# A change to a kernel

A Trainium2 kernel in raw Bass. Each change is traced through the code before it is run; then its result is given, and at the end why.

## The inputs

From the reference program:

~~~python
D_MODEL = 1024
BATCH = 1
SEQ = 512
DEPTH = 2
DEC_BATCH = 8
DEC_SEQ = 8
PAST_LEN = 4096
PAGE_SIZE = 128
N_A_LAYERS = DEPTH // 2
N_B_LAYERS = DEPTH - N_A_LAYERS
D_RNN = D_MODEL
RG_BLOCKS = 8
RG_BLOCK_W = D_RNN // RG_BLOCKS
CONV_W = 4
RG_C = 8.0
HEAD_DIM = 64
N_HEADS = D_MODEL // HEAD_DIM
N_KV_HEADS = 4
GROUP = N_HEADS // N_KV_HEADS
WINDOW = 128
ROPE_THETA = 10000.0
N_KEYS = 128
N_EXPERTS = N_KEYS * N_KEYS
PEER_HEADS = 8
PEER_TOPK = 16
D_KEY = 256
PEER_CHUNK = 128
EPS = 1e-6
kernel_name = 'yoco_rglru_swa_sink_peer_step'
_drawn_inputs = setup_inputs
def setup_inputs(seed: int = 0) -> dict:
    key = jax.random.key(seed)
    ks = jax.random.split(key, 32)
    f32 = jnp.float32
    def nrm(k, shape, scale):
        return jax.random.normal(k, shape, f32) * scale
    def gain(k, shape):
        return 1.0 + 0.02 * jax.random.normal(k, shape, f32)
    na, nb = N_A_LAYERS, N_B_LAYERS
    a0 = jax.random.uniform(ks[10], (na, D_RNN), f32, 0.9, 0.999)
    return {
        'x_prompt': nrm(ks[0], (BATCH, SEQ, D_MODEL), 1.0),
        'x_sample': nrm(ks[1], (DEC_BATCH, DEC_SEQ, D_MODEL), 1.0),
        'state_conv': nrm(ks[2], (na, DEC_BATCH, CONV_W - 1, D_RNN), 1.0),
        'state_h': nrm(ks[3], (na, DEC_BATCH, D_RNN), 0.5),
        'cache_k': nrm(ks[4], (DEC_BATCH, WINDOW, N_KV_HEADS, HEAD_DIM), 1.0),
        'cache_v': nrm(ks[5], (DEC_BATCH, WINDOW, N_KV_HEADS, HEAD_DIM), 1.0),
        'rg_norm': gain(ks[6], (na, D_MODEL)),
        'rg_w_in': nrm(ks[7], (na, D_MODEL, 2 * D_RNN), D_MODEL ** -0.5),
        'rg_conv_w': nrm(ks[8], (na, CONV_W, D_RNN), CONV_W ** -0.5),
        'rg_conv_b': nrm(ks[9], (na, D_RNN), 0.02),
        'rg_wa': nrm(ks[11], (na, RG_BLOCKS, RG_BLOCK_W, RG_BLOCK_W), RG_BLOCK_W ** -0.5),
        'rg_ba': nrm(ks[12], (na, D_RNN), 0.02),
        'rg_wx': nrm(ks[13], (na, RG_BLOCKS, RG_BLOCK_W, RG_BLOCK_W), RG_BLOCK_W ** -0.5),
        'rg_bx': nrm(ks[14], (na, D_RNN), 0.02),
        'rg_lambda': jnp.log(a0) - jnp.log1p(-a0),
        'rg_w_out': nrm(ks[15], (na, D_RNN, D_MODEL), D_RNN ** -0.5),
        'kv_norm': gain(ks[16], (D_MODEL,)),
        'w_kv': nrm(ks[17], (D_MODEL, 2 * N_KV_HEADS * HEAD_DIM), D_MODEL ** -0.5),
        'attn_norm': gain(ks[18], (nb, D_MODEL)),
        'w_q': nrm(ks[19], (nb, D_MODEL, N_HEADS * HEAD_DIM), D_MODEL ** -0.5),
        'sinks': nrm(ks[20], (nb, N_HEADS), 1.0),
        'w_o': nrm(ks[21], (nb, N_HEADS * HEAD_DIM, D_MODEL), (N_HEADS * HEAD_DIM) ** -0.5),
        'ffn_norm': gain(ks[22], (DEPTH, D_MODEL)),
        'peer_wq': nrm(ks[23], (DEPTH, D_MODEL, PEER_HEADS * D_KEY), D_MODEL ** -0.5),
        'peer_subkeys': nrm(ks[24], (DEPTH, 2, N_KEYS, D_KEY // 2), (D_KEY // 2) ** -0.5),
        'peer_u': nrm(ks[25], (DEPTH, N_EXPERTS, D_MODEL), D_MODEL ** -0.5),
        'peer_v': nrm(ks[26], (DEPTH, N_EXPERTS, D_MODEL), 0.1),
        'final_norm': gain(ks[27], (D_MODEL,)),
    }
def setup_inputs(seed=0):
    import zlib
    import numpy as np
    out = dict(_drawn_inputs(seed))
    spreads = {}
    factors = {'rg_ba': 8.0,
     'rg_bx': 7.859,
     'kv_norm': 2.856,
     'attn_norm': 8.0,
     'sinks': 12.006,
     'ffn_norm': 5.47,
     'final_norm': 9.624}
    for name, (base, spread) in spreads.items():
        noise = np.random.default_rng([zlib.crc32(name.encode()), seed]).standard_normal(out[name].shape)
        drawn = base * np.exp(spread * noise) if base else spread * noise
        out[name] = __import__('jax').numpy.asarray(drawn.astype(out[name].dtype))
    for name, factor in factors.items():
        out[name] = (out[name] * factor).astype(out[name].dtype)
    return out
~~~

## The kernel

This version passes the check below. Parts that the changes do not touch are left out, as marked.

~~~python
from contextlib import ExitStack
import concourse.bass as bass
from concourse import mybir
F32 = mybir.dt.float32
F32R = mybir.dt.float32r
U32 = mybir.dt.uint32
ALU = mybir.AluOpType
ACT = mybir.ActivationFunctionType
X = mybir.AxisListType.X
P = 128
D = 1024
NC = D // P
TP, NB, TS = 512, 8, 8
# ... lines 14 to 20 stand in the diff
WIN = 128
NQB = TP // WIN
PH, TOPK = 8, 16
# ... lines 24 to 31 stand in the diff
C_SIN = C_COS + T
# ... lines 33 to 42 left out
P_SINK = P_H0 + NC * NB
# ... lines 44 to 54 left out
class Chain:
    def __init__(self, eng, sem):
        self.eng, self.sem, self.n = eng, sem, 0
    def did(self, ins):
        ins.then_inc(self.sem, 1)
        self.n += 1
# ... lines 61 to 67 stand in the diff
        sems = {}
        def sem(name):
            if name not in sems:
                sems[name] = ctx.enter_context(nc.semaphore(name))
# ... lines 72 to 86 stand in the diff
            xpreS = sb("xpreS", [P, NC, NB, TS + CW - 1], st=st)
# ... lines 88 to 90 left out
            dec = sb("dec", [P, NC, T], st=st)
# ... lines 92 to 130 stand in the diff
            qS = sb("qS", [HD, NB, NH, TS], st=st)
# ... lines 132 to 144 left out
        def halves(lo):
            return ps[:, lo:lo + 2, 0:H2]
        def two(ap):
# ... lines 148 to 153 stand in the diff
            spq.dma_start(xT[:, :, :], xin).then_inc(sem("x_loaded"), 16)
            spq.dma_start(cst[:, :], consts).then_inc(sem("consts_loaded"), 16)
            spq.dma_start(prm[:, :], params).then_inc(sem("consts_loaded"), 16)
            def load_weights(lo, hi):
                for w in range(lo, hi):
# ... lines 159 to 191 stand in the diff
                return ap[bass.ds(n, 1)].rearrange("o p n -> (o p) n")
            def gates_of(l, g):
                src = gate_dram[l].rearrange("b p (g n) -> p b g n", n=2 * GB)
                if isinstance(g, int):
                    return src[:, :, g]
                return src[:, :, bass.ds(g, 1)].rearrange("p b o n -> p b (o n)")
            load_weights(0, W_PQ0)
            spq.wait_ge(sem("pre_copied"), NC)
            spq.wait_ge(sem("d_free"), D_A)
            spq.dma_start(convP, xpre[:, :, TP:TP + CW - 1]).then_inc(sem("states_out"), 16)
            spq.dma_start(convS, xpreS[:, :, :, TS:TS + CW - 1].rearrange("p c b k -> p (c b) k")
                          ).then_inc(sem("states_out"), 16)
# ... lines 204 to 211 stand in the diff
            spq.dma_start(vc_sb[:, :, :], vc).then_inc(sem("vc_loaded"), 16)
            load_weights(W_K, W_Q)
            spq.wait_ge(sem("v_ready"), 1)
            spq.dma_start(vNewP, vtok[:, NQB - 1]).then_inc(sem("out_done"), 16)
            spq.dma_start(vNewS, vtok[0:NB * TS, NQB]).then_inc(sem("out_done"), 16)
            for b in range(NB):
                spq.dma_start(vnew[:, b], vtok[b * TS:(b + 1) * TS, NQB]).then_inc(sem("vnew_loaded"), 16)
# ... lines 219 to 226 stand in the diff
            spq.wait_ge(sem("out_done"), 16 * 4)
        @block.gpsimd
        def _(pool):
            pool.memset(ones[:, :], 1.0).then_inc(sem("ones_ready"), 1)
            pool.memset(xpre[:, :, 0:CW - 1], 0.0).then_inc(sem("pad_ready"), 1)
            pool.dma_start(xpreS[:, :, :, 0:CW - 1].rearrange("p c b k -> p (c b) k"), stconv
# ... lines 233 to 238 stand in the diff
            chain = Chain(act, sem("act_chain"))
            def square(s):
                act.wait_ge(sem("x_ready" if s else "x_loaded"), s if s else 16)
                if s:
                    act.wait_ge(sem("tile_done"), (0, D_PQ0, D_K, D_PQ1, D_N)[s])
                for c in range(NC):
                    act.activation(xn[:, c], xT[:, c], ACT.Square).then_inc(sem("sq_ready"), 1)
                act.wait_ge(sem("ms_ready"), s + 1)
# ... lines 247 to 254 stand in the diff
                act.wait_ge(sem("consts_loaded"), 32)
                act.activation(sp[:, 0], prm[:, P_LAM:P_LAM + NC], ACT.Exp, scale=-1.0
# ... lines 257 to 266 left out
                for f in range(NC):
# ... lines 268 to 273 left out
                    act.activation(xpreS[:, f, :, CW - 1:],
                                   ps[:, b + 1, TP - H2:H2].rearrange("p (b s) -> p b s", b=NB),
                                   ACT.Copy).then_inc(sem("d_free"), 1)
                for k, (d0, dst, bias) in enumerate(((D_A, rg, P_BA), (D_X, ig, P_BX))):
                    for f in range(NC):
                        act.wait_ge(sem("tile_done"), d0 + f + 1)
                        act.activation(two(dst[:, f]), halves(dbank(d0 + f)), ACT.Sigmoid,
                                       bias=prm[:, bias + f:bias + f + 1]).then_inc(sem("d_free"), 1)
# ... lines 282 to 292 left out
                    act.activation(rg[:, f], rg[:, f], ACT.Sqrt).then_inc(sem("mult_ready"), 1)
# ... lines 294 to 363 stand in the diff
                    act.wait_ge(sem("tile_done"), d + 1)
# ... lines 365 to 371 left out
            def attention():
# ... lines 373 to 378 left out
                for u in range(NQB * NKV):
# ... lines 380 to 385 left out
                    act.activation(prT[:, :, :].rearrange("p (b j) k -> p b (j k)", b=2), ps[:, 2:4, :],
                                   ACT.Copy).then_inc(sem("prT_ready"), 1)
# ... lines 388 to 392 left out
                act.activation(pssN[:, :, :].rearrange("p (b j) k -> p b (j k)", b=2), ps[0:TS, 6:8, :],
                               ACT.Copy).then_inc(sem("pssT_ready"), 1)
            rg_lru()
            for l, d0 in ((0, D_PQ0), (1, D_PQ1)):
                if l == 1:
# ... lines 398 to 408 stand in the diff
# ... lines 409 to 421 left out
            def add_residual(d0):
                for f in range(NC):
                    dve.wait_ge(sem("tile_done"), d0 + f + 1)
                    dve.tensor_tensor(two(xT[:, f]), two(xT[:, f]), halves(dbank(d0 + f)), ALU.add
                                      ).then_inc(sem("d_free"), 1)
            def rg_lru():
# ... lines 428 to 494 left out
                for f in range(NC):
                    dve.tensor_tensor(xn[:, f], rg[:, f], gate[:, f], ALU.mult).then_inc(sem("hg_ready"), 1)
# ... lines 497 to 503 stand in the diff
                    for j in range(2 * PH):
                        chain.did(dve.max(sv[:, j, 0:8], sc[:, j]))
# ... lines 506 to 554 left out
                    for a in range(2):
                        chain.did(dve.tensor_tensor(
# ... lines 557 to 562 stand in the diff
                    dve.wait_ge(sem(f"ex_out{l}"), t + 1)
                    chain.did(dve.tensor_reduce(exs[:, 0], ex[:, :, :], X, ALU.add))
                    chain.settle()
                    chain.did(dve.reciprocal(exs[:, 1], exs[:, 0]))
                    chain.settle()
# ... lines 568 to 574 stand in the diff
                dve.wait_ge(sem(f"slot_ready{l}"), TT)
                def batch(it, first):
                    for q in range(4):
                        if not first:
                            dve.wait_ge(sem(f"g_done{l}"), it * 4 + (q - 3))
                        for i in range(4):
                            k = 4 * q + i
                            def col(a):
                                if isinstance(it, int):
                                    return slotT[:, a, it * 16 + k:it * 16 + k + 1]
                                return slotT[:, a, bass.ds(it * 16 + k, 1)]
                            dve.tensor_scalar(hotA[:, k], iota, col(0), None, ALU.is_equal)
                            ins = dve.tensor_scalar(hotB[:, k], iota, col(1), col(2), ALU.is_equal, ALU.mult)
                        ins.then_inc(sem(f"hot{l}"), 1)
                batch(0, True)
                with dve.Fori(1, T // 16) as it:
                    batch(it, False)
            def split_x(l):
                for c in range(NC):
# ... lines 594 to 649 stand in the diff
                for f in range(n):
                    d = d0 + f
# ... lines 652 to 661 left out
            def attention():
# ... lines 663 to 675 left out
                for n in range(NQB):
                    for kv in range(NKV):
# ... lines 678 to 694 left out
                        sk = prm[:, P_SINK + kv * GRP:P_SINK + (kv + 1) * GRP]
# ... lines 696 to 742 left out
                for g in range(GRP):
                    e = g % 2
                    for bb in range(2):
                        ins = dve.tensor_copy(
                            ob[e * HD:(e + 1) * HD, :, TP:T].rearrange("p (k c) (b s) -> p c b k s", k=NKV, b=NB)
                            [:, g // 2, 4 * bb:4 * bb + 4],
                            ps[0:HD, bb, :].rearrange("p (b k g s) -> p g b k s", b=4, k=NKV, g=GRP)[:, g])
                        if g < GRP - 1 or bb == 0:
                            chain.did(ins)
# ... lines 752 to 758 stand in the diff
                if l == 1:
# ... lines 760 to 769 stand in the diff
        def _(pe):
# ... lines 771 to 790 left out
            def rg_gates():
                for w, d0 in ((W_A, D_A), (W_X, D_X)):
                    pe.wait_ge(sem(f"w_loaded{w % RING}"), 16 * (w // RING + 1))
                    for f in range(NC):
# ... lines 795 to 797 left out
                        for h in range(2):
# ... lines 799 to 857 stand in the diff
                                    ins = pe.matmul(ps[:, 4 + 2 * (c % 2) + h, 0:H2],
                                                    w[:, 2 * j + i, c * P:(c + 1) * P],
# ... lines 860 to 883 stand in the diff
                for t in range(TT):
# ... lines 885 to 957 left out
            for l in range(2):
# ... lines 959 to 962 left out
# ... lines 963 to 971 stand in the diff
# ... lines 972 to 989 left out
def kernel(**inputs):
# ... lines 991 to 1009 left out
        np.broadcast_to(sinks, (P, NH)), np.repeat(sinks, TS).reshape(P, 1), subkeys], axis=1)
# ... lines 1011 to 1033 left out
    args = [nc.dram_tensor(k, x.shape, _mybir.dt.from_np(x.dtype), kind="ExternalInput").ap()
# ... lines 1035 to 1040 stand in the diff
    convP = r["convP"].transpose(2, 1, 0).reshape(1, 1, CW - 1, D)
    convS = r["convS"].reshape(P, NC, NB, CW - 1).transpose(2, 3, 1, 0).reshape(1, NB, CW - 1, D)
# ... lines 1043 to 1049 left out
~~~

## The check

Each version is built for the chip and then run in the instruction-level simulator with its race detector on. The run must end, and the outputs must be finite and agree with the reference within bounds. A version can fail by a data race, a semaphore race, a deadlock, NaN or inf, wrong values, a read of memory that it has not written, or a refusal by the build. The simulator fills memory that was never written with NaN and refuses most reads of bytes that still belong to an earlier tile.

## Change 1, to the kernel above

~~~diff
--- before.py
+++ after.py
@@ -14,7 +14,7 @@
 T = TP + NB * TS
 H2 = T // 2
 TT = -(-T // P)
-TPAD = TT * P
+TLO = [min(t * P, T - P) for t in range(TT)]
 CW = 4
 NH, NKV, HD = 16, 4, 64
 GRP = NH // NKV
@@ -24,8 +24,14 @@
 NS = PH * TOPK
 KEYS = 128
 RING = 4
-GB = 96
+GB = 64
 NGB = T // GB
+UB = 8
+NA1 = UB * TT
+NA2 = T // 16
+NA = NA1 + NA2
+GA = NA // 2
+NG = KEYS // 2
 EPS = 1e-6
 BIG = -3.0e38
 C_ID, C_IOTA, C_COS = 0, P, 2 * P
@@ -61,7 +67,7 @@
     def settle(self):
         self.eng.wait_ge(self.sem, self.n)
 def decoder(nc, xin, consts, params, wts, wv, stconv, kcT, kc, vc, uT, v,
-            yT, convP, hOut, kNew, vNewP, vNewS, kKeep, vKeep, convS, gate_dram):
+            yT, convP, hOut, kNew, vNewP, vNewS, kKeep, vKeep, convS, gate_dram, s_dram):
     with ExitStack() as ctx:
         def sb(name, shape, dt=F32, st=ctx):
             return st.enter_context(nc.sbuf_tensor(name, shape, dt))
@@ -72,15 +78,24 @@
             return sems[name]
         ps = ctx.enter_context(nc.psum_tensor("ps", [P, 8, 512], F32))
         xT = sb("xT", [P, NC, T])
-        xn = sb("xn", [P, NC, T])
         cst = sb("cst", [P, C_N])
         prm = sb("prm", [P, P_N])
         wring = sb("wring", [P, RING, NC, P])
         rinv = sb("rinv", [P, T])
         ones = sb("ones", [P, P])
-        slotT = sb("slotT", [P, 3, TPAD])
+        slotT = sb("slotT", [P, 3, T])
         ident = cst[:, C_ID:C_ID + P]
         iota = cst[:, C_IOTA:C_IOTA + P]
+        with ExitStack() as st:
+            sc = sb("sc", [P, 2 * PH, KEYS], st=st)
+            sc2 = sb("sc2", [P, 2 * PH, KEYS], st=st)
+        with ExitStack() as st:
+            hotA = sb("hotA", [P, 16, KEYS], st=st)
+            hotB = sb("hotB", [P, 16, KEYS], st=st)
+        with ExitStack() as st:
+            hh = sb("hh", [P, 4, T], F32R, st=st)
+            hl = sb("hl", [P, 4, T], F32R, st=st)
+        xn = sb("xn", [P, NC, T])
         with ExitStack() as st:
             gate = sb("gate", [P, NC, T], st=st)
             xpre = sb("xpre", [P, NC, TP + CW - 1], st=st)
@@ -92,39 +107,36 @@
             sp = sb("sp", [P, 4, NC], st=st)
             ah0 = sb("ah0", [P, NC, NB], st=st)
             hlast = sb("hlast", [P, NC, 1 + NB], st=st)
-        with ExitStack() as st:
-            qT = sb("qT", [P, 2 * PH, TPAD], st=st)
-            sc = sb("sc", [P, 2 * PH, KEYS], st=st)
-            sc2 = sb("sc2", [P, 2 * PH, KEYS], st=st)
-            sv = sb("sv", [P, 2 * PH, TOPK], st=st)
-            si = sb("si", [P, 2 * PH, TOPK], U32, st=st)
-            sif = sb("sif", [P, 2 * PH, TOPK], st=st)
-            cand = sb("cand", [P, PH, TOPK * TOPK], st=st)
-            cand2 = sb("cand2", [P, PH, TOPK * TOPK], st=st)
-            cv = sb("cv", [P, PH, TOPK], st=st)
-            ci = sb("ci", [P, PH, TOPK], U32, st=st)
-            cab = sb("cab", [P, 2, PH, TOPK], U32, st=st)
-            cabf = sb("cabf", [P, 2, PH, TOPK], st=st)
-            ex = sb("ex", [P, PH, TOPK], st=st)
-            exs = sb("exs", [P, 2, PH], st=st)
-            slot = sb("slot", [P, 3, NS], st=st)
-        with ExitStack() as st:
-            hotA = sb("hotA", [P, 16, KEYS], st=st)
-            hotB = sb("hotB", [P, 16, KEYS], st=st)
-            gblk = sb("gblk", [P, 2, KEYS, GB], st=st)
-        with ExitStack() as st:
-            xh = sb("xh", [P, NC, T], F32R, st=st)
-            xl = sb("xl", [P, NC, T], F32R, st=st)
-            uraw = sb("uraw", [P, 2, NC, P], st=st)
-            uh = sb("uh", [P, 2, NC, P], F32R, st=st)
-            ul = sb("ul", [P, 2, NC, P], F32R, st=st)
-            vraw = sb("vraw", [P, 2, D], st=st)
-            vh = sb("vh", [P, 4, D], F32R, st=st)
-            vl = sb("vl", [P, 4, D], F32R, st=st)
-            gt = sb("gt", [P, 2, NGB, 2, GB], st=st)
-            hg = sb("hg", [P, 2, T], st=st)
-            hh = sb("hh", [P, 4, T], F32R, st=st)
-            hl = sb("hl", [P, 4, T], F32R, st=st)
+        with ExitStack() as peer:
+            xh = sb("xh", [P, NC, T], F32R, st=peer)
+            xl = sb("xl", [P, NC, T], F32R, st=peer)
+            uraw = sb("uraw", [P, 2, NC, P], st=peer)
+            uh = sb("uh", [P, 2, NC, P], F32R, st=peer)
+            ul = sb("ul", [P, 2, NC, P], F32R, st=peer)
+            hg0 = sb("hg0", [P, 2, T], st=peer)
+            with ExitStack() as st:
+                qT = sb("qT", [P, 2 * PH, T], st=st)
+                sv = sb("sv", [P, 2 * PH, TOPK], st=st)
+                si = sb("si", [P, 2 * PH, TOPK], U32, st=st)
+                sif = sb("sif", [P, 2 * PH, TOPK], st=st)
+                cand = sb("cand", [P, PH, TOPK * TOPK], st=st)
+                cand2 = sb("cand2", [P, PH, TOPK * TOPK], st=st)
+                cv = sb("cv", [P, PH, TOPK], st=st)
+                ci = sb("ci", [P, PH, TOPK], U32, st=st)
+                cab = sb("cab", [P, 2, PH, TOPK], U32, st=st)
+                cabf = sb("cabf", [P, 2, PH, TOPK], st=st)
+                ex = sb("ex", [P, PH, TOPK], st=st)
+                exs = sb("exs", [P, 2, PH], st=st)
+                slot = sb("slot", [P, 3, NS], st=st)
+            with ExitStack() as st:
+                gblk = sb("gblk", [P, 2, KEYS, GB], st=st)
+            with ExitStack() as st:
+                vraw = sb("vraw", [P, 2, D], st=st)
+                vh = sb("vh", [P, 4, D], F32R, st=st)
+                vl = sb("vl", [P, 4, D], F32R, st=st)
+                gt = sb("gt", [P, 2, NGB, 2, GB], st=st)
+                hg1 = sb("hg1", [P, 2, T], st=st)
+            hg = (hg0, hg1)
         with ExitStack() as st:
             qR = sb("qR", [HD, NH, T], st=st)
             kR = sb("kR", [HD, NKV, T], st=st)
@@ -148,6 +160,10 @@
             return ap.rearrange("p (h t) -> p h t", h=2)
         def dbank(d):
             return 2 * (d % 2)
+        def wait_stored(eng, l):
+            for i in range(2):
+                eng.wait_ge(sem(f"g_stored{l}_{i}"), 16 * ((NGB + 1 - i) // 2))
+                eng.wait_ge(sem(f"s_stored{l}_{i}"), 16 * (NA // 2))
         block = ctx.enter_context(nc.Block())
         @block.sync
         def _(spq):
@@ -159,33 +175,58 @@
                     if w >= RING:
                         spq.wait_ge(sem("tile_done"), tiles_made(w - RING))
                     spq.dma_start(wring[:, w % RING], wts[w]).then_inc(sem(f"w_loaded{w % RING}"), 16)
-            def store_gates(l):
+            def hidden(l):
+                def step(n, i):
+                    spq.wait_ge(sem(f"u_split{l}"), n + 1)
+                    spq.dma_start(uraw[:, i], tile_of(uT[l], n + 2)).then_inc(sem(f"u_loaded{l}_{i}"), 16)
+                    spq.wait_ge(sem(f"s_free{l}"), n + 1)
+                    spq.dma_start(tile_of(s_dram[l], n), hg0[:, i]).then_inc(sem(f"s_stored{l}_{i}"), 16)
+                for i in range(2):
+                    spq.dma_start(uraw[:, i], uT[l, i]).then_inc(sem(f"u_loaded{l}_{i}"), 16)
+                with spq.Fori(0, NA1 // 2) as it:
+                    for i in range(2):
+                        step(it * 2 + i, i)
                 for b in range(NGB):
+                    with spq.Fori(0, 2) as it:
+                        for i in range(2):
+                            step(it * 2 + (NA1 + 4 * b + i), i)
                     spq.wait_ge(sem(f"g_copied{l}"), GB // 4 * (b + 1))
                     spq.dma_start(gate_dram[l, b], gblk[:, b % 2]).then_inc(sem(f"g_stored{l}_{b % 2}"), 16)
-                for h in range(2):
-                    spq.wait_ge(sem(f"g_stored{l}_{h}"), 16 * NGB // 2)
-            def load_experts(l):
-                def pair(it, first):
+                wait_stored(spq, l)
+            def output(l):
+                def gates_and_v(g, j, fresh):
+                    if not fresh:
+                        spq.wait_ge(sem(f"h_mul{l}"), 2 * g - 2)
+                    spq.dma_start(gt[:, j].rearrange("p b a t -> p b (a t)"),
+                                  gates_of(l, g)).then_inc(sem(f"gt_loaded{l}_{j}"), 16)
+                    for i in range(2):
+                        if not (fresh and j == 0):
+                            spq.wait_ge(sem(f"v_split{l}"), 2 * g + (i - 1))
+                        spq.dma_start(vraw[:, i], tile_of(v[l], 2 * g + i)).then_inc(sem(f"v_loaded{l}_{i}"), 16)
+                def stored_group(g, j, fresh):
+                    for i in range(2):
+                        if not fresh:
+                            spq.wait_ge(sem(f"h_split{l}"), 2 * g + (i - 3))
+                        spq.dma_start(hg[j][:, i], tile_of(s_dram[l], 2 * g + i)
+                                      ).then_inc(sem(f"h_loaded{l}_{j}{i}"), 16)
+                    gates_and_v(g, j, fresh)
+                def new_group(g, j, last):
+                    if not last:
+                        for i in range(2):
+                            spq.wait_ge(sem(f"u_split{l}"), 2 * g + (i + 1))
+                            spq.dma_start(uraw[:, i], tile_of(uT[l], 2 * g + (i + 2))
+                                          ).then_inc(sem(f"u_loaded{l}_{i}"), 16)
+                    gates_and_v(g, j, False)
+                for j in range(2):
+                    stored_group(j, j, True)
+                with spq.Fori(1, GA // 2) as it:
                     for j in range(2):
-                        g = 2 * it + j
-                        for i in range(2):
-                            n = 2 * g + i
-                            if not (first and j == 0):
-                                spq.wait_ge(sem(f"u_split{l}"), n - 1)
-                            spq.dma_start(uraw[:, i], tile_of(uT[l], n)).then_inc(sem(f"u_loaded{l}_{i}"), 16)
-                        if not first:
-                            spq.wait_ge(sem(f"h_mul{l}"), 2 * g - 2)
-                        spq.dma_start(gt[:, j].rearrange("p b a t -> p b (a t)"),
-                                      gates_of(l, g)).then_inc(sem(f"gt_loaded{l}_{j}"), 16)
-                        for i in range(2):
-                            n = 2 * g + i
-                            if not (first and j == 0):
-                                spq.wait_ge(sem(f"v_split{l}"), n - 1)
-                            spq.dma_start(vraw[:, i], tile_of(v[l], n)).then_inc(sem(f"v_loaded{l}_{i}"), 16)
-                pair(0, True)
-                with spq.Fori(1, KEYS // 4) as it:
-                    pair(it, False)
+                        stored_group(it * 2 + j, j, False)
+                with spq.Fori(GA // 2, NG // 2 - 1) as it:
+                    for j in range(2):
+                        new_group(it * 2 + j, j, False)
+                for j in range(2):
+                    new_group(NG - 2 + j, j, j == 1)
             def tile_of(ap, n):
                 if isinstance(n, int):
                     return ap[n]
@@ -204,8 +245,8 @@
             spq.wait_ge(sem("hlast_ready"), 1)
             spq.dma_start(hOut, hlast[:, :, :]).then_inc(sem("states_out"), 16)
             load_weights(W_PQ0, W_K)
-            store_gates(0)
-            load_experts(0)
+            hidden(0)
+            output(0)
             spq.wait_ge(sem("x_ready"), 2)
             spq.dma_start(wv_sb[:, :, :], wv).then_inc(sem("wv_loaded"), 16)
             spq.dma_start(kc_sb[:, :, :, :], kcT).then_inc(sem("kc_loaded"), 16)
@@ -219,8 +260,8 @@
             spq.wait_ge(sem("k_ready"), 2)
             spq.dma_start(kNew, kR[:, :, TP - WIN:T]).then_inc(sem("out_done"), 16)
             load_weights(W_Q, W_N)
-            store_gates(1)
-            load_experts(1)
+            hidden(1)
+            output(1)
             spq.wait_ge(sem("xn_ready"), 6)
             spq.dma_start(yT, xn[:, :, :]).then_inc(sem("out_done"), 16)
             spq.wait_ge(sem("states_out"), 48)
@@ -233,6 +274,12 @@
                            ).then_inc(sem("st_loaded"), 16)
             pool.dma_start(kKeep, kc[:, TS:WIN]).then_inc(sem("kept"), 16)
             pool.dma_start(vKeep, vc.rearrange("p b n -> b p n")[:, TS:WIN]).then_inc(sem("kept"), 16)
+            for l in range(2):
+                with pool.Fori(0, KEYS // 2) as it:
+                    for i in range(2):
+                        pool.wait_ge(sem(f"uh_ready{l}"), it * 2 + (i + 1))
+                        pool.tensor_tensor(ul[:, i], uraw[:, i], uh[:, i].bitcast(F32), ALU.subtract
+                                           ).then_inc(sem(f"u_split{l}"), 1)
             pool.wait_ge(sem("kept"), 32)
         @block.scalar
         def _(act):
@@ -247,8 +294,6 @@
                 act.activation(rinv[:, :], rinv[:, :], ACT.Sqrt).then_inc(sem("rms_ready"), 1)
             def split_x(l):
                 act.wait_ge(sem("xn_ready"), (2, 5)[l])
-                act.wait_ge(sem(f"g_stored{l}_0"), 16 * NGB // 2)
-                act.wait_ge(sem(f"g_stored{l}_1"), 16 * NGB // 2)
                 for c in range(NC):
                     act.activation(xh[:, c], xn[:, c], ACT.Copy).then_inc(sem(f"xh_ready{l}"), 1)
             def rg_lru():
@@ -294,70 +339,91 @@
             def copy_queries(d0):
                 for f in range(2 * PH):
                     act.wait_ge(sem("tile_done"), d0 + f + 1)
-                    act.activation(two(qT[:, f, 0:T]), halves(dbank(d0 + f)), ACT.Copy
+                    act.activation(two(qT[:, f]), halves(dbank(d0 + f)), ACT.Copy
                                    ).then_inc(sem("d_free"), 1)
-            def topk(l):
+            def hidden(l):
+                def split_u(n, i, fresh):
+                    act.wait_ge(sem(f"u_loaded{l}_{i}"), (n - i) * 8 + 16)
+                    if not fresh:
+                        act.wait_ge(sem(f"s_full{l}"), n - 1)
+                    act.activation(uh[:, i], uraw[:, i], ACT.Copy).then_inc(sem(f"uh_ready{l}"), 1)
+                def step(n, i, fresh):
+                    split_u(n + 1, 1 - i, fresh and i == 0)
+                    act.wait_ge(sem(f"s_full{l}"), n + 1)
+                    if not fresh:
+                        act.wait_ge(sem(f"s_stored{l}_{i}"), (n - i) * 8)
+                    act.activation(two(hg0[:, i]), halves(2 * i), ACT.Gelu).then_inc(sem(f"s_free{l}"), 1)
                 def copy_scores(t):
                     act.wait_ge(sem(f"sc_done{l}"), t + 1)
                     if t:
                         act.wait_ge(sem(f"sc_read{l}"), t)
                     act.activation(sc[:, :, :].rearrange("p (b j) k -> p b (j k)", b=4), ps[:, 4:8, :],
                                    ACT.Copy).then_inc(sem(f"sc_copied{l}"), 1)
+                def copy_gates(n, b, k):
+                    for q in range(4):
+                        act.wait_ge(sem(f"g_done{l}"), (n - NA1) * 4 + (q + 1))
+                        act.activation(gblk[:, b % 2, :, bass.ds(k + 4 * q, 4)],
+                                       ps[:, 4 + q, :].rearrange("p (t k) -> p k t", t=4),
+                                       ACT.Copy).then_inc(sem(f"g_copied{l}"), 1)
                 copy_scores(0)
+                split_u(0, 0, True)
                 for t in range(TT):
+                    if t == 0:
+                        for i in range(2):
+                            step(i, i, True)
+                    with act.Fori(1 if t == 0 else UB // 2 * t, UB // 2 * t + UB // 2 - 1) as it:
+                        for i in range(2):
+                            step(it * 2 + i, i, False)
                     if t + 1 < TT:
                         copy_scores(t + 1)
+                    for i in range(2):
+                        step(UB * (t + 1) - 2 + i, i, False)
                     act.wait_ge(sem(f"ex_in{l}"), t + 1)
                     act.activation(ex[:, :, :], ex[:, :, :], ACT.Exp).then_inc(sem(f"ex_out{l}"), 1)
                     act.wait_ge(sem(f"turned{l}"), t + 1)
-                    act.activation(slotT[:, :, t * P:(t + 1) * P],
-                                   ps[:, 0, 0:3 * P].rearrange("p (a t) -> p a t", a=3),
+                    act.activation(slotT[:, :, TLO[t]:TLO[t] + P], ps[:, 1:4, H2:H2 + P],
                                    ACT.Copy).then_inc(sem(f"slot_ready{l}"), 1)
-            def copy_gates(l):
                 for b in range(NGB):
                     if b >= 2:
                         act.wait_ge(sem(f"g_stored{l}_{b % 2}"), 16 * (b // 2))
-                    with act.Fori(0, GB // 16) as it:
-                        for q in range(4):
-                            act.wait_ge(sem(f"g_done{l}"), it * 4 + (b * (GB // 4) + q + 1))
-                            act.activation(
-                                gblk[:, b % 2, :, bass.ds(it * 16 + 4 * q, 4)],
-                                ps[:, q, :].rearrange("p (t k) -> p k t", t=4),
-                                ACT.Copy).then_inc(sem(f"g_copied{l}"), 1)
-            def experts(l):
-                def step(it, j, first, last):
-                    g = 2 * it + j
+                    with act.Fori(0, 2) as it:
+                        for i in range(2):
+                            n = it * 2 + (NA1 + 4 * b + i)
+                            step(n, i, False)
+                            copy_gates(n, b, it * 32 + 16 * i)
+                split_u(NA + 1, 1, False)
+            def output(l):
+                def split_v_h(g, j, fresh):
+                    for i in range(2):
+                        act.wait_ge(sem(f"v_loaded{l}_{i}"), g * 16 + 16)
+                        if not fresh:
+                            act.wait_ge(sem(f"o_full{l}"), g * 8 - 8)
+                        act.activation(vh[:, 2 * j + i], vraw[:, i], ACT.Copy).then_inc(sem(f"vh_ready{l}"), 1)
+                    for i in range(2):
+                        act.wait_ge(sem(f"h_mul{l}"), 2 * g + (i + 1))
+                        act.activation(hh[:, 2 * j + i], hg[j][:, i], ACT.Copy).then_inc(sem(f"hh_ready{l}"), 1)
+                def new_group(g, j, last):
                     if not last:
                         for i in range(2):
-                            n = 2 * g + 2 + i
-                            act.wait_ge(sem(f"u_loaded{l}_{i}"), 16 * g + 32)
-                            act.wait_ge(sem(f"s_full{l}"), n - 1)
+                            act.wait_ge(sem(f"u_loaded{l}_{i}"), g * 16 + 32)
+                            act.wait_ge(sem(f"s_full{l}"), 2 * g + (i + 1))
                             act.activation(uh[:, i], uraw[:, i], ACT.Copy).then_inc(sem(f"uh_ready{l}"), 1)
                     for i in range(2):
-                        n = 2 * g + i
-                        act.wait_ge(sem(f"s_full{l}"), n + 1)
-                        if not first or j:
-                            act.wait_ge(sem(f"h_split{l}"), n - 1)
-                        act.activation(two(hg[:, i]), halves(2 * i), ACT.Gelu).then_inc(sem(f"s_free{l}"), 1)
-                    for i in range(2):
-                        act.wait_ge(sem(f"v_loaded{l}_{i}"), 16 * g + 16)
-                        if not first:
-                            act.wait_ge(sem(f"o_full{l}"), 8 * g - 8)
-                        act.activation(vh[:, 2 * j + i], vraw[:, i], ACT.Copy).then_inc(sem(f"vh_ready{l}"), 1)
-                    for i in range(2):
-                        n = 2 * g + i
-                        act.wait_ge(sem(f"h_mul{l}"), n + 1)
-                        act.activation(hh[:, 2 * j + i], hg[:, i], ACT.Copy).then_inc(sem(f"hh_ready{l}"), 1)
-                for i in range(2):
-                    act.wait_ge(sem(f"u_loaded{l}_{i}"), 16)
-                    act.activation(uh[:, i], uraw[:, i], ACT.Copy).then_inc(sem(f"uh_ready{l}"), 1)
+                        act.wait_ge(sem(f"s_full{l}"), 2 * g + (i + 1))
+                        act.wait_ge(sem(f"h_split{l}"), 2 * g + (i - 3))
+                        act.activation(two(hg[j][:, i]), halves(2 * i), ACT.Gelu).then_inc(sem(f"s_free{l}"), 1)
+                    split_v_h(g, j, False)
+                wait_stored(act, l)
                 for j in range(2):
-                    step(0, j, True, False)
-                with act.Fori(1, KEYS // 4 - 1) as it:
+                    split_v_h(j, j, True)
+                with act.Fori(1, GA // 2) as it:
                     for j in range(2):
-                        step(it, j, False, False)
+                        split_v_h(it * 2 + j, j, False)
+                with act.Fori(GA // 2, NG // 2 - 1) as it:
+                    for j in range(2):
+                        new_group(it * 2 + j, j, False)
                 for j in range(2):
-                    step(KEYS // 4 - 1, j, False, j == 1)
+                    new_group(NG - 2 + j, j, j == 1)
             def rope_shift(first_tile, n):
                 for f in range(n):
                     d = first_tile + f
@@ -398,11 +464,10 @@
                     square(2)
                     attention()
                 square((1, 3)[l])
+                split_x(l)
                 copy_queries(d0)
-                topk(l)
-                copy_gates(l)
-                split_x(l)
-                experts(l)
+                hidden(l)
+                output(l)
             square(4)
         @block.vector
         def _(dve):
@@ -497,7 +562,7 @@
                 add_residual(D_OUT)
                 dve.wait_ge(sem("d_free"), D_PQ0)
                 dve.wait_ge(sem("states_out"), 48)
-                dve.memset(qT[:, :, T:TPAD], 0.0).then_inc(sem("x_ready"), 1)
+                dve.memset(rinv[:, 0:1], 0.0).then_inc(sem("x_ready"), 1)
             def topk(l):
                 def tile(t):
                     dve.wait_ge(sem(f"sc_copied{l}"), t + 1)
@@ -557,6 +622,8 @@
                             eq[a], eq[a], f4[:, :, a].unsqueeze(2).broadcast_to([P, PH, TOPK, TOPK]),
                             ALU.mult))
                     chain.settle()
+                    if t:
+                        dve.wait_ge(sem(f"turned{l}"), t)
                     for a in range(2):
                         chain.did(dve.tensor_reduce(slot[:, a].rearrange("p (h k) -> p h k", h=PH), eq[a],
                                                     X, ALU.add))
@@ -568,7 +635,6 @@
                     dve.tensor_tensor(slot[:, 2].rearrange("p (h k) -> p h k", h=PH), ex[:, :, :],
                                       exs[:, 1].unsqueeze(2).broadcast_to([P, PH, TOPK]), ALU.mult
                                       ).then_inc(sem(f"slots{l}"), 1)
-                    dve.wait_ge(sem(f"turned{l}"), t + 1)
                 for t in range(TT):
                     tile(t)
             def one_hots(l):
@@ -594,56 +660,47 @@
                     dve.wait_ge(sem(f"xh_ready{l}"), c + 1)
                     dve.tensor_tensor(xl[:, c], xn[:, c], xh[:, c].bitcast(F32), ALU.subtract
                                       ).then_inc(sem(f"xl_ready{l}"), 1)
-            def experts(l):
-                def lo_u(n, i):
-                    dve.wait_ge(sem(f"uh_ready{l}"), n + 1)
-                    dve.tensor_tensor(ul[:, i], uraw[:, i], uh[:, i].bitcast(F32), ALU.subtract
-                                      ).then_inc(sem(f"u_split{l}"), 1)
+            def output(l):
                 def evac(g, c):
-                    dve.wait_ge(sem(f"o_full{l}"), 8 * g + (c + 1))
+                    dve.wait_ge(sem(f"o_full{l}"), g * 8 + (c + 1))
                     dve.tensor_tensor(two(xT[:, c]), two(xT[:, c]), halves(4 + 2 * (c % 2)), ALU.add
                                       ).then_inc(sem(f"o_free{l}"), 1)
-                def step(it, j, first, last):
-                    g = 2 * it + j
+                def step(g, j, first, stored):
                     def ev(c):
                         if not (first and j == 0):
                             evac(g - 1, c)
                     for i in range(2):
                         ev(i)
-                        if not last:
-                            lo_u(2 * g + 2 + i, i)
-                    for i in range(2):
-                        n = 2 * g + i
+                        if stored:
+                            dve.wait_ge(sem(f"h_loaded{l}_{j}{i}"), (g - j) * 8 + 16)
+                        else:
+                            dve.wait_ge(sem(f"s_free{l}"), 2 * g + (i + 1))
+                        dve.wait_ge(sem(f"gt_loaded{l}_{j}"), (g - j) * 8 + 16)
+                        hb = hg[j][:, i].rearrange("p (b t) -> p b t", b=NGB)
+                        dve.tensor_tensor(hb, hb, gt[:, j, :, i], ALU.mult).then_inc(sem(f"h_mul{l}"), 1)
+                    for i in range(2):
                         ev(2 + i)
-                        dve.wait_ge(sem(f"s_free{l}"), n + 1)
-                        dve.wait_ge(sem(f"gt_loaded{l}_{j}"), 16 * it + 16)
-                        dve.tensor_tensor(hg[:, i].rearrange("p (b t) -> p b t", b=NGB),
-                                          hg[:, i].rearrange("p (b t) -> p b t", b=NGB),
-                                          gt[:, j, :, i], ALU.mult).then_inc(sem(f"h_mul{l}"), 1)
-                    for i in range(2):
-                        n = 2 * g + i
-                        ev(4 + i)
-                        dve.wait_ge(sem(f"vh_ready{l}"), n + 1)
+                        dve.wait_ge(sem(f"vh_ready{l}"), 2 * g + (i + 1))
                         dve.tensor_tensor(vl[:, 2 * j + i], vraw[:, i], vh[:, 2 * j + i].bitcast(F32),
                                           ALU.subtract).then_inc(sem(f"v_split{l}"), 1)
                     for i in range(2):
-                        n = 2 * g + i
+                        ev(4 + i)
+                        dve.wait_ge(sem(f"hh_ready{l}"), 2 * g + (i + 1))
+                        dve.tensor_tensor(hl[:, 2 * j + i], hg[j][:, i], hh[:, 2 * j + i].bitcast(F32),
+                                          ALU.subtract).then_inc(sem(f"h_split{l}"), 1)
+                    for i in range(2):
                         ev(6 + i)
-                        dve.wait_ge(sem(f"hh_ready{l}"), n + 1)
-                        dve.tensor_tensor(hl[:, 2 * j + i], hg[:, i], hh[:, 2 * j + i].bitcast(F32),
-                                          ALU.subtract).then_inc(sem(f"h_split{l}"), 1)
-                for i in range(2):
-                    lo_u(i, i)
                 for j in range(2):
-                    step(0, j, True, False)
-                with dve.Fori(1, KEYS // 4 - 1) as it:
+                    step(j, j, True, True)
+                with dve.Fori(1, GA // 2) as it:
                     for j in range(2):
-                        step(it, j, False, False)
-                for j in range(2):
-                    step(KEYS // 4 - 1, j, False, j == 1)
+                        step(it * 2 + j, j, False, True)
+                with dve.Fori(GA // 2, NG // 2) as it:
+                    for j in range(2):
+                        step(it * 2 + j, j, False, False)
                 for c in range(NC):
-                    evac(KEYS // 2 - 1, c)
-                dve.wait_ge(sem(f"o_free{l}"), KEYS // 2 * NC)
+                    evac(NG - 1, c)
+                dve.wait_ge(sem(f"o_free{l}"), NG * NC)
                 dve.memset(sm0, 0.0).then_inc(sem("x_ready"), 1)
             sm0 = rinv[:, 0:1]
             def rope(d0, n, dst):
@@ -752,7 +809,7 @@
                 ins.then_inc(sem("o_copied"), 1)
                 add_residual(D_O)
                 dve.wait_ge(sem("d_free"), D_PQ1)
-                dve.memset(qT[:, :, T:TPAD], 0.0).then_inc(sem("x_ready"), 1)
+                dve.memset(rinv[:, 0:1], 0.0).then_inc(sem("x_ready"), 1)
             sm0b = rc[:, 0, 0:1]
             rg_lru()
             for l, (s, off) in enumerate(((1, N_F0), (3, N_F1))):
@@ -760,10 +817,10 @@
                     attention()
                 norm_stats(s)
                 norm_apply(off)
+                split_x(l)
                 topk(l)
                 one_hots(l)
-                split_x(l)
-                experts(l)
+                output(l)
             norm_stats(4)
             norm_apply(N_FIN)
         @block.tensor
@@ -799,59 +856,68 @@
                             ins = pe.matmul(ps[:, dbank(d) + h, 0:H2], wring[:, w % RING, f],
                                             xc[:, f, h * H2:(h + 1) * H2], start=True, stop=True)
                         ins.then_inc(sem("tile_done"), 1)
-            def topk(l):
+            def up(l, n, i, fresh):
+                pe.wait_ge(sem(f"u_split{l}"), n + 1)
+                if not fresh:
+                    pe.wait_ge(sem(f"s_free{l}"), n - 1)
+                for c in range(NC):
+                    for k, (w, x) in enumerate(((uh, xh), (uh, xl), (ul, xh))):
+                        for h in range(2):
+                            ins = pe.matmul(ps[:, 2 * i + h, 0:H2], w[:, i, c], x[:, c, h * H2:(h + 1) * H2],
+                                            start=(c == 0 and k == 0), stop=(c == NC - 1 and k == 2))
+                ins.then_inc(sem(f"s_full{l}"), 1)
+            def hidden(l):
                 def scores(t):
                     if t:
                         pe.wait_ge(sem(f"sc_copied{l}"), t)
                     for j in range(2 * PH):
                         sk = P_SK + (2 * l + j % 2) * KEYS
                         ins = pe.matmul(ps[:, 4 + j // 4, (j % 4) * P:(j % 4 + 1) * P],
-                                        qT[:, j, t * P:(t + 1) * P], prm[:, sk:sk + KEYS], start=True, stop=True)
+                                        qT[:, j, TLO[t]:TLO[t] + P], prm[:, sk:sk + KEYS], start=True, stop=True)
                     ins.then_inc(sem(f"sc_done{l}"), 1)
+                def gates(n, first):
+                    for q in range(4):
+                        pe.wait_ge(sem(f"hot{l}"), (n - NA1) * 4 + (q + 1))
+                        if not first:
+                            pe.wait_ge(sem(f"g_copied{l}"), (n - NA1) * 4 + (q - 3))
+                        for i in range(4):
+                            k = 4 * q + i
+                            ins = pe.matmul(ps[:, 4 + q, i * P:(i + 1) * P], hotB[:, k], hotA[:, k],
+                                            start=True, stop=True)
+                        ins.then_inc(sem(f"g_done{l}"), 1)
                 pe.wait_ge(sem("d_free"), (D_K, D_N)[l])
+                pe.wait_ge(sem(f"xl_ready{l}"), NC)
                 scores(0)
                 for t in range(TT):
                     if t + 1 < TT:
                         scores(t + 1)
+                    if t == 0:
+                        for i in range(2):
+                            up(l, i, i, True)
+                    with pe.Fori(1 if t == 0 else UB // 2 * t, UB // 2 * (t + 1)) as it:
+                        for i in range(2):
+                            up(l, it * 2 + i, i, False)
                     pe.wait_ge(sem(f"slots{l}"), t + 1)
                     if t:
                         pe.wait_ge(sem(f"slot_ready{l}"), t)
                     for a in range(3):
-                        ins = pe.transpose(ps[:, 0, a * P:(a + 1) * P], slot[:, a], ident)
+                        ins = pe.transpose(ps[:, 1 + a, H2:H2 + P], slot[:, a], ident)
                     ins.then_inc(sem(f"turned{l}"), 1)
-            def gate_matrix(l):
-                pe.wait_ge(sem(f"slot_ready{l}"), TT)
-                def batch(it, first):
-                    for q in range(4):
-                        pe.wait_ge(sem(f"hot{l}"), it * 4 + (q + 1))
-                        if not first:
-                            pe.wait_ge(sem(f"g_copied{l}"), it * 4 + (q - 3))
-                        for i in range(4):
-                            k = 4 * q + i
-                            ins = pe.matmul(ps[:, q, i * P:(i + 1) * P], hotB[:, k], hotA[:, k],
-                                            start=True, stop=True)
-                        ins.then_inc(sem(f"g_done{l}"), 1)
-                batch(0, True)
-                with pe.Fori(1, T // 16) as it:
-                    batch(it, False)
-            def experts(l):
-                def up(g, i, first):
-                    n = 2 * g + i
-                    pe.wait_ge(sem(f"u_split{l}"), n + 1)
-                    if not first:
-                        pe.wait_ge(sem(f"s_free{l}"), n - 1)
-                    for c in range(NC):
-                        for k, (w, x) in enumerate(((uh, xh), (uh, xl), (ul, xh))):
-                            for h in range(2):
-                                ins = pe.matmul(ps[:, 2 * i + h, 0:H2], w[:, i, c], x[:, c, h * H2:(h + 1) * H2],
-                                                start=(c == 0 and k == 0), stop=(c == NC - 1 and k == 2))
-                    ins.then_inc(sem(f"s_full{l}"), 1)
+                for i in range(4):
+                    up(l, NA1 + i, i % 2, False)
+                    gates(NA1 + i, i == 0)
+                with pe.Fori((NA1 + 4) // 2, NA // 2) as it:
+                    for i in range(2):
+                        n = it * 2 + i
+                        up(l, n, i, False)
+                        gates(n, False)
+            def output(l):
                 def down(g, j, first):
                     pe.wait_ge(sem(f"v_split{l}"), 2 * g + 2)
                     pe.wait_ge(sem(f"h_split{l}"), 2 * g + 2)
                     for c in range(NC):
                         if not (first and c < 2):
-                            pe.wait_ge(sem(f"o_free{l}"), 8 * g + (c - 1))
+                            pe.wait_ge(sem(f"o_free{l}"), g * 8 + (c - 1))
                         for i in range(2):
                             for k, (w, x) in enumerate(((vh, hh), (vh, hl), (vl, hh))):
                                 for h in range(2):
@@ -860,24 +926,25 @@
                                                     x[:, 2 * j + i, h * H2:(h + 1) * H2],
                                                     start=(i == 0 and k == 0), stop=(i == 1 and k == 2))
                         ins.then_inc(sem(f"o_full{l}"), 1)
-                pe.wait_ge(sem(f"xl_ready{l}"), NC)
+                def up_group(g):
+                    for i in range(2):
+                        up(l, 2 * g + i, i, False)
                 pe.wait_ge(sem(f"g_copied{l}"), T // 4)
-                for i in range(2):
-                    up(0, i, True)
                 for j in range(2):
-                    for i in range(2):
-                        up(1 + j, i, False)
                     down(j, j, j == 0)
-                with pe.Fori(1, KEYS // 4 - 1) as it:
+                with pe.Fori(1, GA // 2 - 1) as it:
                     for j in range(2):
-                        for i in range(2):
-                            up(2 * it + (1 + j), i, False)
-                        down(2 * it + j, j, False)
-                g = KEYS // 2 - 2
-                for i in range(2):
-                    up(g + 1, i, False)
-                down(g, 0, False)
-                down(g + 1, 1, False)
+                        down(it * 2 + j, j, False)
+                down(GA - 2, 0, False)
+                up_group(GA)
+                down(GA - 1, 1, False)
+                with pe.Fori(GA // 2, NG // 2 - 1) as it:
+                    for j in range(2):
+                        up_group(it * 2 + (j + 1))
+                        down(it * 2 + j, j, False)
+                up_group(NG - 1)
+                down(NG - 2, 0, False)
+                down(NG - 1, 1, False)
             def attention():
                 project(W_K, D_K, 2, xn)
                 pe.wait_ge(sem("wv_loaded"), 16)
@@ -963,9 +1030,8 @@
                 sum_squares((1, 3)[l])
                 pe.wait_ge(sem("xn_ready"), (2, 5)[l])
                 project((W_PQ0, W_PQ1)[l], (D_PQ0, D_PQ1)[l], 2 * PH, xn)
-                topk(l)
-                gate_matrix(l)
-                experts(l)
+                hidden(l)
+                output(l)
             sum_squares(4)
 def _shape_constants():
     import numpy as np
@@ -1035,6 +1101,7 @@
             for k, x in arrays.items()]
     args += [nc.dram_tensor(k, s, f32, kind="ExternalOutput").ap() for k, s in outs.items()]
     args.append(nc.dram_tensor("gate_dram", (2, NGB, P, KEYS * GB), f32, kind="Internal").ap())
+    args.append(nc.dram_tensor("s_dram", (2, NA, P, T), f32, kind="Internal").ap())
     decoder(nc, *args)
     r = _run(nc, [arrays], core_ids=[0]).results[0]
     y = r["yT"].transpose(2, 1, 0).reshape(T, D)
~~~

### Trace

1. Hunks in order.
 - Constants: TPAD goes; TLO = [0,128,256,384,448]; GB=64, NGB=9, UB=8, NA1=40, NA2=36, NA=76, GA=38, NG=64.
 - Allocation: `sc/sc2`, `hotA/hotB` and `hh/hl` now share bytes with `xn`. `xh..ul, hg0` stay live across three sub-stacks (top-k, `gblk`, v/gt/hg1).
 - sync: new `hidden` and `output`, `s_dram`, semaphores `s_stored`, `h_loaded`.
 - pool: new loop writing `ul`.
 - act: Gelu, score, slot and gate copies interleaved; slots read from banks 1..3.
 - vector: `turned` wait moved, `lo_u` removed, x_ready memset now on `rinv`.
 - tensor: `up` interleaved with scores, transposes and gates; gates in banks 4..7.
 - Host: one more DRAM tensor.

2. Space. The old widest region (experts) was 36864+24576+8192+32768+9216+4608+18432 = 134656 bytes. The new one is 66048 + max(61504 top-k, 65536 gblk, 54784 output) = 131584. `slotT` shrinks by 768. `xn` keeps its 18432 and the three overlays need 16384, 16384 and 18432. The total falls, so space closes.

3. Is `xn` dead when `sc` is written? `copy_scores(0)` waits `sc_done`, and PE issues scores only after `pe.wait_ge(sem(f"xl_ready{l}"), NC)` and after its own projection. Those are the last reads of `xn`. `hotA` is written after `slot_ready` TT. `hh` is written after act has waited for the last `g_done`, when PE has read every hot. The next `xn` write follows the x_ready that comes after the last evacuation. Closed.

4. Is the region free when sync loads `uraw`? It lies at 36864..45056 of the region. For l=0, `load_weights(W_PQ0, W_K)` ends with a `tile_done` wait on query tiles, which follow x_ready 1 and so `states_out` 48. For l=1 it covers `kR` (36864..46080), which the kNew DMA reads, and no printed line before the load waits on `out_done`. The old memset of `qT[:, 15, T:TPAD]` wrote 40704..40960, which is kR head 1, tokens 384..447, also read by kNew. The passing order therefore put the vector engine behind that DMA before x_ready 3, through lines left out. Sync reaches `uraw` only after query tiles that follow x_ready 3. No fault is shown.

5. Streaming counts in `hidden`. `split_u(n)` waits `(n-i)*8+16`: 16 for n=0,1; 32 for n=2; 624 for n=76. Sync loads n+2 after `u_split` n+1, reaching 77 at n=75. `uh` reuse waits `s_full` n-1, so up(n-2) is done. `hg0[:, i]` reuse waits `s_stored` `(n-i)*8`, 16 at n=2, the store of n=0. Pool writes `ul` only after `uh_ready`, which act raised after that `s_full` wait. Pool operands are all SBUF. Act covers 0..7, 8..15, ..., 32..39, as PE does, then 40..75. Closed.

6. Gates. hot, g_done and g_copied advance four per n. Block b covers 4 n's, 16 copies, matching `GB // 4 * (b + 1)`. `g_stored` ends at 5 and 4 stores, matching `(NGB + 1 - i) // 2`. First use of banks 4..7 waits `hot`, which follows `slot_ready` TT and all score copies. Closed.

7. `output`. Groups 0..37 are loaded: `h_loaded` `(g-j)*8+16` gives 16, then 32. Reload waits `h_split` 2g+i-3, the group two back. The first new group, 38: PE runs up 76 and 77 after down 36, with `s_free` 75 and 76 already met. Act then splits 78 and 79 at `u_loaded` 640, after `s_full` 77 and 78. Last: up 126,127, down 62, down 63. v, gt and hg1 overlay `gblk`, and sync and act pass `wait_stored` first; `vl` follows `vh_ready`. No cycle appears.

8. The overlap tile. Tile 4 takes tokens 448..575, rewriting slots 448..511 with the same recomputed tokens. `slot_ready` and `turned` order both act copies. `qT` is written over all 576 columns, so the lost padding memset is not needed. The `rinv` memset comes after that norm's reads and before the next square starts. Closed.

9. Transposes among `up`. They write `ps[:, 1 + a, H2:H2 + P]`, banks 1, 2, 3, columns 288..415. `up` writes banks 0,1 (i=0) or 2,3 (i=1), columns 0..287. Can the transposes of tile t meet act's Gelu reads of n=8t+6 and 8t+7? PE waits `slots` t+1, which needs `ex_out` t+1, and act issues Exp after both Gelus. That direction is closed.

10. The other direction: act's slot copy against the next `up`. Act waits `turned` t+1, then reads `ps[:, 1:4, H2:H2 + P]`, banks 1..3. PE, having raised `turned`, next does `up(8t+8, i=0)` into banks 0 and 1, after `scores(t+2)` when t+2<5. What holds it?
 - `s_free` ≥ n-1 = 8t+7: supplied by Gelu 8t+6, before the slot copy.
 - `u_split` ≥ 8t+9: uh of 8t+8 was made by `split_u(n + 1, ...)` in step 8t+7, also before it; pool then runs independently.
 - `scores(t+2)` waits `sc_copied` t+2, supplied by `copy_scores(t+1)`, earlier in the same act iteration.
 - `slot_ready` t+1 is waited only before the next transposes.
 None orders it after the slot copy.

11. Numbers. At t=3 PE raises turned=4 and has no scores left (t+2=5). up(32) needs s_free 31 and u_split 33, neither behind slot copy 3. Its second matmul, c=0, k=0, h=1, writes bank 1 columns 0..287 while act may be reading bank 1 columns 288..415. At t=4, up(40) does the same. up(33) is safe: `u_split` 34 needs `split_u(33)` in step 32, behind the slot copy on act's queue. So bank 1 alone is exposed.

12. Do disjoint columns excuse it? The Trainium skill's PSUM page says TensorE writing and ScalarE reading one bank and quadrant together raises a collision even at disjoint columns, and that semaphores must guard by bank, not address. All 128 partitions are used on both sides, so every quadrant is shared. Bytes do not overlap, so a purely byte-level detector would stay silent. A start=True there clears bits, not data, so values would then remain right.

13. Overlap is likely: the slot copy reads 3×128 elements while the bank-1 matmul is only one 288-column matmul behind `up`'s start, and pool has usually finished 8t+8 during the Exp, reduce and reciprocal chain.

14. Weighing. Counts, aliasing, space and hand-offs close. One access pair stays unordered: act's slot copy out of bank 1 against PE's `up(8t+8)` into bank 1, first possible after tile 0 and most exposed after tiles 3 and 4. It is a PSUM bank conflict unless only bytes are compared. The forecast is a data race, with a pass as the main alternative.

Verdict before the run: it fails with a data race (chance of passing: 42 in 100).

### Result

The version failed with a data race.

~~~text
PsumBankConflict: PSUM bank conflict (core 0): PE WRITE(ps) and the earlier Activation READ(ps) both use PSUM bank 1, partitions 0-31, and nothing orders them: the earlier instruction is Activation instruction #137 and engine PE is only synchronized with Activation instructions through #136.
Prior Instruction I-1935 : ACT Activation wait:S[turned0]>=1 out=[dt.float32@slotT_set:[[1728, 128], [576, 3], [1, 128]]] in=[dt.float32@ps_set+800:[[4096, 128], [512, 3], [1, 128]], 0, 1, 0] func=ActivationFunctionType.Copy  update:S[slot_ready0]++1
Current Instruction I-10134 :  PE Matmult out=[dt.float32@ps_set+512:[[4096, 128], [1, 288]]] in=[dt.float32r@xh_set+288:[[4608, 128], [1, 288]], dt.float32r@uh_set:[[2048, 128], [1, 128]]] start_tensor_calc=True stop_tensor_calc=False tile_size=(128, 128) tile_position=(0, 0) 
~~~

## Trying a fix

Step 10 found this. Activation #137 is tile 0's slot copy (`turned0` ≥ 1); the PE Matmult, `uh_set` with `xh_set+288` into `ps_set+512`, is `up(8)`, h=1, bank 1. PE must wait for `slot_ready` t+1 directly after each transpose set, tile 4 included.

~~~diff
--- before.py
+++ after.py
@@ -899,9 +899,8 @@
                             up(l, it * 2 + i, i, False)
                     pe.wait_ge(sem(f"slots{l}"), t + 1)
-                    if t:
-                        pe.wait_ge(sem(f"slot_ready{l}"), t)
                     for a in range(3):
                         ins = pe.transpose(ps[:, 1 + a, H2:H2 + P], slot[:, a], ident)
                     ins.then_inc(sem(f"turned{l}"), 1)
+                    pe.wait_ge(sem(f"slot_ready{l}"), t + 1)
                 for i in range(4):
                     up(l, NA1 + i, i % 2, False)
~~~

The moved wait puts every slot copy before the next `up`, and before the next transposes, so the old wait is not needed. The copy needs only `turned` t+1, already raised by PE, so no cycle arises; the counts run 1 to 5 in each layer. No space changes. The remaining risk is a second unordered access, in `output` or in the overlaid buffers, that this early stop concealed. Chance of passing: 77 in 100.

The patched version passed the check.

The pass confirms that a wait on the slot copy's own semaphore before the next `up` closes the conflict, and the check met no second fault behind it; the patched version was not run on a chip. The patch cures. "directly after each transpose set" is not forced: `scores(t + 2)` writes only banks 4..7, so for tiles 0 to 2 the wait could follow those scores. Their overlap with the copy, and bank 0's first matmul's, is given up.

## Why change 1 failed

The deciding rule is that of the Trainium skill's PSUM page: PSUM is guarded by bank and quadrant, even at disjoint columns, and the checker applies it too. Before the change no `up` was interleaved with scores, transposes and gates. The transposes used bank 0, whose next writers, the next transposes and the first gate matmuls, waited on `slot_ready`.

By that page an actual overlap on a chip raises PSUM_COLLISION and mostly corrupts the read; not run.

The trace in hindsight. The forecast was right. Steps 10 to 12 decided it, and they hold. The message names tile 0, the first case that step 14 allowed, and settles step 12's doubt about a byte-level detector: the checker works by bank. Step 4 (the kNew read ahead of the `uraw` load) and the `rinv` part of step 8 rested on left-out lines; the patched version keeps both and passes, which supports them in the simulator only. Step 13's claim that overlap is likely is a timing guess, not run.

To carry over. When matmuls are interleaved with a copy out of PSUM, list every bank the copy reads and find, for each next TensorE write into that bank on a 32-partition quadrant that the copy reads, a wait that can pass only after that copy (for example on its own semaphore, on one that a later compute instruction of its engine supplies, or on one that another engine raises after waiting for either), even if the columns are disjoint.
